# A change to a kernel

A Trainium2 kernel in raw Bass. Each change is traced through the code before it is run; then its result is given, and at the end why.

## The inputs

From the reference program:

~~~python
D_MODEL = 1024
BATCH = 1
SEQ = 2048
DEPTH = 1
SSM_WIDTH = D_MODEL // 2
SSM_GROUP = 16
SSM_GROUPS = SSM_WIDTH // SSM_GROUP
SSM_STATE = 64
SB_HEAD_DIM = 64
SB_WIDTH = D_MODEL // 2
SB_HEADS = SB_WIDTH // SB_HEAD_DIM
MIX_WIDTH = SSM_WIDTH + SB_WIDTH
IN_WIDTH = SSM_WIDTH + 3 * SB_WIDTH
Q_BLOCK = 128
MEM_LEN = 256
XA_HEADS = 4
XA_HEAD_DIM = 128
XA_WIDTH = XA_HEADS * XA_HEAD_DIM
D_FF = 4 * D_MODEL
NORM_EPS = 1e-6
DT_MIN = 1e-3
DT_MAX = 1e-1
kernel_name = "hymba_s5_stickbreaking_block"
_drawn_inputs = setup_inputs
def setup_inputs(seed: int = 0) -> dict:
    key = jax.random.key(seed)
    ks = jax.random.split(key, 32)
    def nrm(k, shape, scale):
        return jax.random.normal(k, shape, jnp.float32) * scale
    def gain(k, shape):
        return 1.0 + 0.01 * jax.random.normal(k, shape, jnp.float32)
    L = DEPTH
    n = jnp.arange(SSM_STATE, dtype=jnp.float32)
    return {
        "x": nrm(ks[0], (BATCH, SEQ, D_MODEL), 1.0),
        "mem": nrm(ks[1], (BATCH, MEM_LEN, D_MODEL), 1.0),
        "g_mix": gain(ks[2], (L, D_MODEL)),
        "w_in": nrm(ks[3], (L, D_MODEL, IN_WIDTH), D_MODEL ** -0.5),
        "ssm_a_re": -0.5 + 0.01 * jax.random.normal(ks[4], (L, SSM_GROUPS, SSM_STATE), jnp.float32),
        "ssm_a_im": jnp.pi * n + 0.01 * jax.random.normal(ks[5], (L, SSM_GROUPS, SSM_STATE), jnp.float32),
        "ssm_log_dt": jax.random.uniform(ks[6], (L, SSM_GROUPS), jnp.float32, math.log(DT_MIN), math.log(DT_MAX)),
        "ssm_b_re": nrm(ks[7], (L, SSM_GROUPS, SSM_STATE, SSM_GROUP), (2 * SSM_GROUP) ** -0.5),
        "ssm_b_im": nrm(ks[8], (L, SSM_GROUPS, SSM_STATE, SSM_GROUP), (2 * SSM_GROUP) ** -0.5),
        "ssm_c_re": nrm(ks[9], (L, SSM_GROUPS, SSM_GROUP, SSM_STATE), 0.5),
        "ssm_c_im": nrm(ks[10], (L, SSM_GROUPS, SSM_GROUP, SSM_STATE), 0.5),
        "ssm_d": nrm(ks[11], (L, SSM_WIDTH), 1.0),
        "ssm_w_glu": nrm(ks[12], (L, SSM_WIDTH, SSM_WIDTH), SSM_WIDTH ** -0.5),
        "sb_g_q": gain(ks[13], (L, SB_HEAD_DIM)),
        "sb_g_k": gain(ks[14], (L, SB_HEAD_DIM)),
        "g_out_ssm": gain(ks[15], (L, SSM_WIDTH)),
        "g_out_sb": gain(ks[16], (L, SB_WIDTH)),
        "w_out": nrm(ks[17], (L, MIX_WIDTH, D_MODEL), MIX_WIDTH ** -0.5),
        "g_xa": gain(ks[18], (L, D_MODEL)),
        "g_mem": gain(ks[19], (L, D_MODEL)),
        "xa_w_q": nrm(ks[20], (L, D_MODEL, XA_WIDTH), D_MODEL ** -0.5),
        "xa_w_kv": nrm(ks[21], (L, D_MODEL, 2 * XA_WIDTH), D_MODEL ** -0.5),
        "xa_g_q": gain(ks[22], (L, XA_HEAD_DIM)),
        "xa_g_k": gain(ks[23], (L, XA_HEAD_DIM)),
        "xa_w_o": nrm(ks[24], (L, XA_WIDTH, D_MODEL), XA_WIDTH ** -0.5),
        "g_mlp": gain(ks[25], (L, D_MODEL)),
        "w_up": nrm(ks[26], (L, D_MODEL, D_FF), D_MODEL ** -0.5),
        "w_down": nrm(ks[27], (L, D_FF, D_MODEL), D_FF ** -0.5),
    }
def setup_inputs(seed=0):
    import zlib
    import numpy as np
    out = dict(_drawn_inputs(seed))
    spreads = {}
    factors = {'g_mix': 6.438,
     'ssm_a_re': 8.0,
     'sb_g_q': 8.0,
     'sb_g_k': 8.0,
     'g_out_ssm': 8.0,
     'g_out_sb': 8.0,
     'g_xa': 8.0,
     'g_mem': 8.0,
     'xa_g_q': 8.0,
     'xa_g_k': 8.0,
     'g_mlp': 7.411}
    for name, (base, spread) in spreads.items():
        noise = np.random.default_rng([zlib.crc32(name.encode()), seed]).standard_normal(out[name].shape)
        drawn = base * np.exp(spread * noise) if base else spread * noise
        out[name] = __import__('jax').numpy.asarray(drawn.astype(out[name].dtype))
    for name, factor in factors.items():
        out[name] = (out[name] * factor).astype(out[name].dtype)
    return out
~~~

## The kernel

This version passes the check below. Parts that the changes do not touch are left out, as marked.

~~~python
import math
from contextlib import ExitStack, contextmanager
from concourse import mybir
F32 = mybir.dt.float32
F32R = mybir.dt.float32r
BF16 = mybir.dt.bfloat16
I32 = mybir.dt.int32
ALU = mybir.AluOpType
ACT = mybir.ActivationFunctionType
AX_X = mybir.AxisListType.X
P = 128
BANK = 512
D_MODEL = 1024
SEQ = 2048
# ... lines 15 to 19 left out
HEAD = 64
SB_WIDTH = HEADS * HEAD
# ... lines 22 to 25 left out
D_FF = 4096
# ... lines 27 to 29 left out
CHUNKS = SEQ // SUB
DMA = 16
# ... lines 32 to 72 left out
def input_projection(nc, x, g_mix, w_in, g_q, g_k, u_dram, q_dram, k_dram, v_dram):
    ROWS = 256
    STEPS = SEQ // ROWS
    with ExitStack() as ctx:
        def sb(name, shape, dt=F32):
            return ctx.enter_context(nc.sbuf_tensor("p_" + name, shape, dt))
        def ps(name, shape):
            return ctx.enter_context(nc.psum_tensor("p_" + name, shape, F32))
# ... lines 81 to 85 left out
        gq_row = sb("gq_row", [P, 2, HEAD])
# ... lines 87 to 93 left out
        qs = sb("qs", [P, 2, HEADS, 2, HEAD])
# ... lines 95 to 100 left out
        acc = [ps(f"acc{i}", [P, BANK]) for i in range(4)]
# ... lines 102 to 134 left out
        def steps(eng, body):
            with eng.Fori(0, STEPS - 2, 2) as c:
                body(c, 0, True)
                body(c + 1, 1, True)
            body(STEPS - 2, 0, True)
            body(STEPS - 1, 1, False)
        @block.sync
        def _(sp):
# ... lines 143 to 159 left out
            def body(c, b, more):
                if more:
                    load_x(c + 1)
                def store_qk(n):
                    row = c * ROWS + n // 2 * P
                    sp.wait_ge(qk_out.sem, qk_out.at(c, n + 1))
                    sp.dma_start((q_dram, k_dram)[n % 2][:, :, row:row + P].rearrange("h d t -> d h t"),
                                 qt[:, n % 2, :, :]).then_inc(qk_stored[n % 2].sem, DMA)
                def store_v(j):
                    row = c * ROWS + j * P
                    sp.wait_ge(copied.sem, copied.at(c, j + 1))
                    sp.dma_start(v_dram[row:row + P, :], v_out[:, j, :]).then_inc(v_stored[j].sem, DMA)
# ... lines 172 to 187 left out
            for c in range(STEPS):
                body(c, c % 2, c < STEPS - 1)
            for tally in SYNC_TALLIES:
                sp.wait_ge(tally.sem, tally.at(STEPS - 1, tally.per))
        @block.gpsimd
        def _(pool):
# ... lines 194 to 197 left out
            def body(c, b, more):
                for j in range(2):
                    for n in (2 * j, 2 * j + 1):
                        pool.wait_ge(qk_normed.sem, qk_normed.at(c, n + 1))
                        view = qn[:, n % 2, :].rearrange("p (h d) -> p h d", h=HEADS)
                        gain = gq_row[:, n % 2, None, :].to_broadcast([P, HEADS, HEAD])
# ... lines 204 to 292 left out
        def _(dve):
# ... lines 294 to 320 left out
            def norm_qk(c, j):
# ... lines 322 to 325 left out
                rsqrt_mean(dve, link, qstat[:, 0, :], HEAD, qstat[:, 1, :], qstat[:, 2, :], qstat[:, 3, :])
                for n in (2 * j, 2 * j + 1):
                    dve.wait_ge(qk_lo.sem, qk_lo.at(c - 1, n + 3) if n < 2 else qk_lo.at(c, n - 1))
                    scale = qstat[:, 2, (n % 2) * HEADS:(n % 2 + 1) * HEADS]
                    dve.tensor_tensor(qn[:, n % 2, :].rearrange("p (h d) -> p h d", h=HEADS),
                                      acc[ACC(c_par, (0, 1, 3, 4)[n])][:, :].rearrange("p (h d) -> p h d", h=HEADS),
                                      scale[:, :, None].to_broadcast([P, HEADS, HEAD]), ALU.mult
# ... lines 333 to 352 left out
        def _(pe):
# ... lines 354 to 361 left out
                mm.then_inc(h_turned.sem, 1)
            def turn_qk(c, n):
                pe.wait_ge(qk_lo.sem, qk_lo.at(c, n + 1))
                pe.wait_ge(qk_out.sem, qk_out.at(c - 1, 4) if n == 0 else qk_out.at(c, n))
                for h in range(HEADS):
                    mm = pe.transpose(tq_ps[:, h, :], qs[:, n % 2, h, :, :].rearrange("p s d -> p (s d)"), ident[:, :])
                mm.then_inc(qk_turned.sem, 1)
            def await_bank(c, n):
                prev, cc = n - 4, c
                if prev < 0:
                    prev, cc = prev + 10, c - 1
                if prev in (0, 1, 3, 4):
                    pe.wait_ge(qk_normed.sem, qk_normed.at(cc, (0, 1, 3, 4).index(prev) + 1))
                else:
                    pe.wait_ge(copied.sem, copied.at(cc, (2, 5, 6, 7, 8, 9).index(prev) + 1))
            def rows_product(c, b, n):
                j, kind = n // 3, n % 3
                await_bank(c, n)
                pe.wait_ge(w_split, 4 * (kind + 1))
                cols = slice(SSM_WIDTH * (kind + 1), SSM_WIDTH * (kind + 2))
                rows = slice(j * P, (j + 1) * P)
                out = acc[ACC(b, n)][:, :]
                for k in range(KC):
                    pe.matmul(out, ht_hi[b][:, k, rows], w_hi[:, k, cols], start=(k == 0), stop=False)
                    pe.matmul(out, ht_hi[b][:, k, rows], w_lo[:, k, cols], start=False, stop=False)
                    mm = pe.matmul(out, ht_lo[b][:, k, rows], w_hi[:, k, cols], start=False, stop=(k == KC - 1))
                mm.then_inc(product.sem, 1)
            def feature_product(c, b, f):
                await_bank(c, 6 + f)
                pe.wait_ge(w_split, W_PIECES)
                cols = slice(f * P, (f + 1) * P)
                out = acc[ACC(b, 6 + f)][:, 0:ROWS]
                for k in range(KC):
                    pe.matmul(out, w_hi[:, k, cols], ht_hi[b][:, k, :], start=(k == 0), stop=False)
                    pe.matmul(out, w_hi[:, k, cols], ht_lo[b][:, k, :], start=False, stop=False)
                    mm = pe.matmul(out, w_lo[:, k, cols], ht_hi[b][:, k, :], start=False, stop=(k == KC - 1))
                mm.then_inc(product.sem, 1)
            turn_h(0, 0)
            turn_h(0, 1)
            def body(c, b, more):
                pe.wait_ge(h_hi.sem, h_hi.at(c, 2))
                pe.wait_ge(h_lo.sem, h_lo.at(c, 2))
                rows_product(c, b, 0)
                rows_product(c, b, 1)
                rows_product(c, b, 2)
                if more:
                    turn_h(c + 1, 0)
                rows_product(c, b, 3)
                turn_qk(c, 0)
                rows_product(c, b, 4)
                turn_qk(c, 1)
                rows_product(c, b, 5)
                if more:
                    turn_h(c + 1, 1)
                feature_product(c, b, 0)
                feature_product(c, b, 1)
                turn_qk(c, 2)
                feature_product(c, b, 2)
                turn_qk(c, 3)
                feature_product(c, b, 3)
            steps(pe, body)
def W_PIECE(n):
    part = (n // 4 + 1) % 4
    return 2 * (n % 4), slice(part * 512, (part + 1) * 512)
def ACC(parity, n):
    return (10 * parity + n) % 4
def attention_units():
    units = []
    for i in range(SEQ // P):
        tiles = i + 1
        if tiles <= 8:
            units.append((i, 0, tiles * P, True, True))
        else:
            cut = tiles // 2
            units.append((i, cut * P, tiles * P, True, False))
            units.append((i, 0, cut * P, False, True))
    return units
def stick_breaking(nc, q_dram, k_dram, v_dram, yt_dram, ahead):
    BLOCKS = SEQ // P
    HALF = SEQ // 2
# ... lines 442 to 447 stand in the diff
    PER_STEP = N // STEPS
    ONS, WS, WTS = 3, 3, 4
    TURN_LAG, COPY_LAG, GATHER_LAG, Y_LAG = 2, 4, 4, 7
    with ExitStack() as ctx:
        def sb(name, shape, dt=F32):
            return ctx.enter_context(nc.sbuf_tensor("a_" + name, shape, dt))
        sem = ctx.enter_context(semaphores(nc, "a_"))
# ... lines 455 to 462 stand in the diff
        wt = [sb(f"wt{b}", [P, WIDE // P, P]) for b in range(WTS)]
        one = sb("one", [P, 1])
        ident = sb("ident", [P, P])
        ident16 = sb("ident16", [P, P], BF16)
        never16 = sb("never16", [P, P], BF16)
        z_ps = [ctx.enter_context(nc.psum_tensor(f"a_ps_z{b}", [P, WIDE], F32)) for b in range(2)]
        wt_ps = [ctx.enter_context(nc.psum_tensor(f"a_ps_wt{b}", [P, BANK], F32)) for b in range(2)]
        y_ps = [ctx.enter_context(nc.psum_tensor(f"a_ps_y{b}", [P, BANK], F32)) for b in range(2)]
        ahead_loaded = sem("ahead_loaded")
        constants = sem("constants")
        ones_ready = sem("ones_ready")
        q_loaded = [sem(f"q_loaded{h}") for h in range(2)]
        k_loaded = [sem(f"k_loaded{h}") for h in range(2)]
        v_loaded = [sem(f"v_loaded{h}") for h in range(2)]
        y_stored = [sem(f"y_stored{h}") for h in range(2)]
        scored = sem("scored")
        sig_on = sem("sig_on")
        sig_off = sem("sig_off")
        scanned = sem("scanned")
        weighed = sem("weighed")
        turned = sem("turned")
        copied_a = sem("copied_a")
        copied_d = sem("copied_d")
        gathered = sem("gathered")
        y_copied = sem("y_copied")
        groups = [(m, t0, min(4, (s[4] - s[3]) // P - t0)) for m, s in enumerate(SLOTS)
                  for t0 in range(0, (s[4] - s[3]) // P, 4)]
        first_group = [next(i for i, g in enumerate(groups) if g[0] == m) for m in range(N)] + [len(groups)]
        by_act = [g % 3 != 2 for g in range(len(groups))]
        acts_before = [sum(by_act[:g]) for g in range(len(groups) + 1)]
        blocks_of = [s * BLOCKS + i for s, a, i, *_ in SLOTS]
        final_slot = [max(m for m in range(N) if blocks_of[m] == n) for n in range(STEPS * BLOCKS)]
        block = ctx.enter_context(nc.Block())
        def wait(eng, of, count):
            if count > 0:
                eng.wait_ge(of, count)
        def wait_copied(eng, g):
            wait(eng, copied_a, acts_before[g + 1])
            wait(eng, copied_d, g + 1 - acts_before[g + 1])
        @block.sync
        def _(sp):
            def load_half(s, half):
                cols = slice(half * HALF, (half + 1) * HALF)
                r = (2 * s + half) % 3
                if s > 0:
                    scores_of_q = final_slot[(s - 1) * BLOCKS + (BLOCKS // 2 - 1 if half == 0 else BLOCKS - 1)] + 1
                    wait(sp, scored, scores_of_q)
                for a in range(2):
                    sp.dma_start(q2[a][:, cols].bitcast(F32), q_dram[2 * s + a, :, cols]).then_inc(q_loaded[half], DMA)
                step_out = s - 1 if half else s - 2
                wait(sp, scored, (step_out + 1) * PER_STEP)
                for a in range(2):
                    for dst, part in ((k2_hi[a][r], 0), (k2_lo[a][r], 1)):
                        for copy in range(2):
                            sp.dma_start(dst[copy * HEAD:(copy + 1) * HEAD, :].bitcast(F32),
                                         k_dram[2 * s + a, part * HEAD:(part + 1) * HEAD, cols]).then_inc(k_loaded[half], DMA)
# ... lines 519 to 530 stand in the diff
            for s in range(STEPS):
                store_half(s, 0)
                if s + 1 < STEPS:
                    load_half(s + 1, 0)
# ... lines 535 to 542 stand in the diff
            pool.wait_ge(constants, 2)
            pool.tensor_copy(ident16[:, :], ident[:, :]).then_inc(constants, 1)
            pool.memset(never16[:, :], 0.0).then_inc(constants, 1)
            pool.wait_ge(constants, 4)
            pool.affine_select(out=never16[:, :], in_=never16[:, :], compare_op=ALU.is_gt, fill=-1e30, base=0,
                               pattern=[[-1, P]], channel_multiplier=1).then_inc(constants, 1)
            for m, (s, a, i, k0, k1, first, last) in enumerate(SLOTS):
                at = SEQ - (i + 1) * P
                pool.wait_ge(scanned, m + 1)
                pool.wait_ge(sig_on, m + 1)
                if m >= WS:
                    pool.wait_ge(turned, first_group[m - WS + 1])
                pool.tensor_tensor(w[m % WS][:, 0:k1 - k0], on[m % ONS][:, 0:k1 - k0],
                                   left[a][i % 2][:, at + k0 + 1:at + k1 + 1], ALU.mult).then_inc(weighed, 1)
        @block.scalar
        def _(act):
            def sigmoids(m):
                s, a, i, k0, k1, first, last = SLOTS[m]
                z = z_ps[m % 2][:, 0:k1 - k0]
                act.wait_ge(scored, m + 1)
                if m >= ONS:
                    act.wait_ge(weighed, m - ONS + 1)
                act.activation(on[m % ONS][:, 0:k1 - k0], z, ACT.Sigmoid, scale=SCALE).then_inc(sig_on, 1)
                act.activation(z, z, ACT.Sigmoid, scale=-SCALE).then_inc(sig_off, 1)
            def copies(m):
                for g in range(first_group[m], first_group[m + 1]):
                    if by_act[g]:
                        _, t0, n = groups[g]
                        act.wait_ge(turned, g + 1)
                        if m >= WTS:
                            act.wait_ge(gathered, m - WTS + 1)
                        act.activation(wt[m % WTS][:, t0:t0 + n, :], wt_ps[g % 2][:, 0:n * P].rearrange("p (t q) -> p t q", q=P),
                                       ACT.Copy).then_inc(copied_a, 1)
            for m in range(N + COPY_LAG):
                if m < N:
                    sigmoids(m)
                if m >= COPY_LAG:
                    copies(m - COPY_LAG)
        @block.vector
        def _(dve):
            for a in range(2):
# ... lines 584 to 590 stand in the diff
                dve.wait_ge(sig_off, m + 1)
                if blocks_of[m] >= 2:
                    dve.wait_ge(weighed, final_slot[blocks_of[m] - 2] + 1)
                if not first:
                    dve.wait_ge(scanned, m - 1)
                dve.tensor_tensor_scan(left[a][i % 2][:, at + k0:at + k1][:, ::-1], z_ps[m % 2][:, 0:k1 - k0][:, ::-1],
                                       one[:, 0:1].to_broadcast([P, k1 - k0]),
                                       1.0 if first else left[a][i % 2][:, at + k1:at + k1 + 1],
                                       ALU.mult, ALU.bypass).then_inc(scanned, 1)
            def copies(m):
                for g in range(first_group[m], first_group[m + 1]):
                    if not by_act[g]:
                        _, t0, n = groups[g]
                        dve.wait_ge(turned, g + 1)
                        if m >= WTS:
                            dve.wait_ge(gathered, m - WTS + 1)
                        dve.tensor_copy(wt[m % WTS][:, t0:t0 + n, :],
                                        wt_ps[g % 2][:, 0:n * P].rearrange("p (t q) -> p t q", q=P)
# ... lines 609 to 619 stand in the diff
                if COPY_LAG <= m < N + COPY_LAG:
                    copies(m - COPY_LAG)
                if m < N:
                    scan(m)
# ... lines 624 to 629 stand in the diff
                    half = i // (BLOCKS // 2)
                    pe.wait_ge(q_loaded[half], (s + 1) * 2 * DMA)
                    pe.wait_ge(k_loaded[half], (s + 1) * 8 * DMA)
                if m >= 2:
                    pe.wait_ge(scanned, m - 1)
                c0 = k0
                while c0 < k1:
                    c1 = min(c0 + BANK - (c0 - k0) % BANK, k1, (c0 // HALF + 1) * HALF)
                    r = (2 * s + c0 // HALF) % 3
                    cols = slice(c0 % HALF, c0 % HALF + c1 - c0)
                    out = z_ps[m % 2][:, c0 - k0:c1 - k0]
                    diagonal = first and c1 == k1
                    opens = (c0 - k0) % BANK == 0
                    closes = c1 == k1 or (c1 - k0) % BANK == 0
                    pe.matmul(out, q2[a][:, i * P:(i + 1) * P], k2_hi[a][r][:, cols], start=opens, stop=False)
                    mm = pe.matmul(out, q2[a][:, i * P:(i + 1) * P], k2_lo[a][r][:, cols], start=False, stop=closes and not diagonal)
                    if diagonal:
                        mm = pe.matmul(z_ps[m % 2][:, k1 - P - k0:k1 - k0], ident16[:, :], never16[:, :],
                                       start=False, stop=True)
                    c0 = c1
                mm.then_inc(scored, 1)
            def turn(m):
                pe.wait_ge(weighed, m + 1)
                for g in range(first_group[m], first_group[m + 1]):
                    _, t0, n = groups[g]
                    if g >= 2:
                        wait_copied(pe, g - 2)
                    for t in range(n):
                        mm = pe.transpose(wt_ps[g % 2][:, t * P:(t + 1) * P], w[m % WS][:, (t0 + t) * P:(t0 + t + 1) * P],
                                          ident[:, :])
                    mm.then_inc(turned, 1)
            def gather(m):
                s, a, i, k0, k1, first, last = SLOTS[m]
                wait_copied(pe, first_group[m + 1] - 1)
# ... lines 664 to 675 stand in the diff
            score(1)
            for m in range(N + GATHER_LAG):
                if m + 2 < N:
                    score(m + 2)
                if TURN_LAG <= m < N + TURN_LAG:
                    turn(m - TURN_LAG)
                if m >= GATHER_LAG:
                    gather(m - GATHER_LAG)
def ssm_scan(nc, a_re, a_im, log_dt, b_re, b_im, c_re, c_im, u_dram, y_dram):
    PC = SSM_STATE
    G = SSM_GROUPS
    C = SSM_GROUP
    LEVELS = int(math.log2(CHUNKS))
    with ExitStack() as ctx:
        def sb(name, shape, dt=F32):
            return ctx.enter_context(nc.sbuf_tensor("s_" + name, shape, dt))
        def ps(name, shape):
            return ctx.enter_context(nc.psum_tensor("s_ps_" + name, shape, F32))
        sem = ctx.enter_context(semaphores(nc, "s_"))
        ident = sb("ident", [P, P])
        swap = sb("swap", [P, P])
        a_rows = sb("a_rows", [G, 2, 2, PC])
        lam = sb("lam", [P, 2, G])
        dt = sb("dt", [P, G])
        num = sb("num", [P, 16, G])
        sgn = sb("sgn", [P, 1])
        abar = sb("abar", [P, 2, G])
        coef = sb("coef", [P, 2, G])
        pw = sb("pw", [P, SUB + 1, 2, G])
        dbl = sb("dbl", [P, LEVELS, 2, G])
        b_in = sb("b_in", [P, 2, G, C])
        bb = sb("bb", [P, 2, G, C])
        c_rows = sb("c_rows", [P, 4, 3, PC])
        cc = sb("cc", [P, 2, G * C])
        t_in = sb("t_in", [P, G, SUB, C])
        mat_out = sb("mat_out", [P, G, SUB + 1, C])
        mat_in = sb("mat_in", [P, G, P])
        kern = sb("kern", [C, G, P])
        mat_within = sb("mat_within", [P, G, P])
        scratch = sb("scratch", [P, G, C])
        pool_scratch = [sb(f"pool_scratch{i}", [P, G, C]) for i in range(2)]
        cross = scratch[:, :, :].rearrange("p g c -> p (g c)").rearrange("p (n a g) -> p n a g", a=2, g=G)
        scratch2 = sb("scratch2", [P, G, C])
        u = sb("u", [P, G, CHUNKS])
        a_mat = [sb(f"a_mat{b}", [P, 2, LEVELS, P]) for b in range(4)]
        turned_part = sb("turned_part", [P, LEVELS, P])
        plain_part = [sb(f"plain_part{b}", [P, LEVELS, P]) for b in range(2)]
        s = [sb(f"s{b}", [P, 2, CHUNKS]) for b in range(4)]
        y = [sb(f"y{b}", [P, 2, CHUNKS]) for b in range(2)]
        bank = [ps(f"bank{i}", [P, BANK]) for i in range(8)]
        consts = sem("consts")
        params_in = sem("params_in")
        u_in = sem("u_in")
        dve_link = sem("dve_link")
        params_turned = sem("params_turned")
        params_read = sem("params_read")
        angles = sem("angles")
        sines = sem("sines")
        powers = sem("powers")
        in_rows = sem("in_rows")
        out_rows = sem("out_rows")
        out_rows_p = sem("out_rows_p")
        in_turned = sem("in_turned")
        in_copied = sem("in_copied")
        kern_made = sem("kern_made")
        kern_copied = sem("kern_copied")
        cleared = sem("cleared")
        within_in = sem("within_in")
        PAIRS = G // 2
        plain_ready = sem("plain_ready")
        turned_ready = sem("turned_ready")
        a_ready = sem("a_ready")
        v_made = sem("v_made")
        term_made = [sem(f"term_made{i}") for i in range(2)]
        s_ready = [sem(f"s_ready{i}") for i in range(2)]
        y_made = sem("y_made")
        y_copied = sem("y_copied")
        y_stored = [sem(f"y_stored{i}") for i in range(2)]
        STEP = LEVELS + 1
        POOL_POWERS = range(SUB // 2 + 1, SUB + 1)
        block = ctx.enter_context(nc.Block())
        @block.sync
        def _(sp):
            for part, src in ((0, a_re), (1, a_im)):
                for copy in range(2):
                    sp.dma_start(a_rows[:, part, copy, :], src).then_inc(params_in, DMA)
# ... lines 762 to 766 left out
            for part, src in enumerate((c_re, c_im, c_re)):
                sp.dma_start(c_rows[:, :, part, :], src.rearrange("(s g) c p -> (g c) s p", s=4)).then_inc(params_in, DMA)
# ... lines 769 to 777 left out
            for p in range(PAIRS):
                sp.wait_ge(y_copied, p + 1)
                for i in range(2):
                    g = 2 * p + i
                    sp.dma_start(y_dram[g * C:(g + 1) * C, :, :].rearrange("c l n -> l c n"), y[p % 2][:, i, :]
                                 ).then_inc(y_stored[p % 2], DMA)
            for b in range(2):
                sp.wait_ge(y_stored[b], PAIRS * DMA)
# ... lines 786 to 822 left out
        def _(act):
# ... lines 824 to 844 left out
            for p in range(PAIRS):
# ... lines 846 to 849 left out
                if p >= 2:
                    act.wait_ge(y_stored[p % 2], p // 2 * 2 * DMA)
                act.activation(y[p % 2][:, :, :], bank[2 + p % 2][:, :].rearrange("p (g n) -> p g n", g=2),
                               ACT.Copy).then_inc(y_copied, 1)
# ... lines 854 to 983 left out
        def _(pe):
            pe.wait_ge(consts, 2)
            pe.wait_ge(params_in, 12 * DMA)
            for part in range(2):
                pe.transpose(bank[0][:, part * G:(part + 1) * G], a_rows[:, part, :, :].rearrange("g a p -> g (a p)"),
# ... lines 989 to 1029 left out
            def make_y(p):
                pe.wait_ge(s_ready[p % 2], (p // 2 + 1) * STEP)
                if p >= 2:
                    pe.wait_ge(y_copied, p - 1)
# ... lines 1034 to 1054 left out
class MixInputs:
    ROWS = 512
# ... lines 1057 to 1061 left out
    def __init__(self, nc, ctx, x, u_dram, y_ssm_dram, d_skip, w_glu, g_ssm, g_sb, w_out):
        def sb(name, *shape):
            return ctx.enter_context(nc.sbuf_tensor("n_" + name, [P, *shape], F32))
# ... lines 1065 to 1080 left out
    def load_x(self, sp, c, j, done):
        row = c * self.ROWS + j * P
        sp.dma_start(self.xt[:, j, :], self.x[row:row + P, :]).then_inc(done, DMA)
# ... lines 1084 to 1101 left out
def mix_heads(nc, first, yt_dram, x1_dram):
    ROWS, TILES, NF, RAW, W_GLU = first.ROWS, first.TILES, first.NF, first.RAW, first.W_GLU
    STEPS = SEQ // ROWS
    PRODUCTS = 2 * TILES
    with ExitStack() as ctx:
        def sb(name, shape, dt=F32):
            return ctx.enter_context(nc.sbuf_tensor("m_" + name, shape, dt))
        def ps(name, shape):
            return ctx.enter_context(nc.psum_tensor("m_ps_" + name, shape, F32))
# ... lines 1111 to 1132 left out
        glu_ps = [ps(f"glu{i}", [P, BANK]) for i in range(2)]
        sum_ps = ps("sum", [P, BANK])
# ... lines 1135 to 1166 left out
        def w_piece(n):
            if n < W_GLU:
                rows = slice(2 * n, 2 * n + 2)
# ... lines 1170 to 1174 left out
        def _(sp):
# ... lines 1176 to 1184 left out
            def load_ys(c):
# ... lines 1186 to 1191 left out
                sp.dma_start(ys[:, :, :], yt_dram[:, c * ROWS:(c + 1) * ROWS].rearrange("(f p) r -> p f r", p=P)
# ... lines 1193 to 1201 left out
            for c in range(STEPS):
                more = c + 1 < STEPS
                if more:
                    load_ys(c + 1)
                for j in range(TILES):
                    if j == 1 and c + 2 < STEPS:
                        load_uy(c + 2)
                    row = c * ROWS + j * P
                    sp.wait_ge(added.sem, added.at(c, TILES + j + 1))
                    sp.dma_start(x1_dram[row:row + P, :], xt[:, j, :]).then_inc(stored[j].sem, DMA)
# ... lines 1212 to 1215 left out
            for tally in stored:
                sp.wait_ge(tally.sem, tally.at(STEPS - 1, DMA))
        @block.gpsimd
        def _(pool):
# ... lines 1220 to 1222 left out
            with pool.Fori(0, STEPS) as c:
# ... lines 1224 to 1237 left out
        def _(act):
# ... lines 1239 to 1292 left out
            with act.Fori(0, STEPS - 1) as c:
                body(c, True)
            body(STEPS - 1, False)
        @block.vector
        def _(dve):
# ... lines 1298 to 1345 left out
            def add(c, i, count=None):
                half, j = i // TILES, i % TILES
                if i == 0:
                    dve.wait_ge(normed.sem, normed.at(c, 1))
                if half == 0:
# ... lines 1351 to 1354 left out
                dve.scalar_tensor_tensor(xt[:, j, :], mix_ps[i % 2][:, :], norm[:, half, j:j + 1], xt[:, j, :],
# ... lines 1356 to 1368 left out
            with dve.Fori(0, STEPS - 1) as c:
                body(c, True)
            body(STEPS - 1, False)
        @block.tensor
        def _(pe):
# ... lines 1374 to 1380 left out
            def glu(c, f):
                pe.wait_ge(g_low.sem, g_low.at(c, NF))
                pe.wait_ge(gated.sem, gated.at(c, f - 1) if f >= 2 else gated.at(c - 1, f + 3))
                cols = slice(f * P, (f + 1) * P)
# ... lines 1385 to 1388 left out
            def sums(c):
                pe.wait_ge(folded.sem, folded.at(c, 4))
                pe.wait_ge(normed.sem, normed.at(c - 1, 1))
                for half, squares in enumerate((y2_sq, ys_sq)):
                    for j in range(TILES):
                        mm = pe.matmul(sum_ps[:, half * TILES + j:half * TILES + j + 1], squares[:, 0, j * P:(j + 1) * P],
                                       ones[:, :], start=True, stop=True)
                mm.then_inc(summed.sem, 1)
            def product(c, i, hi, lo, rows):
                pe.wait_ge(added.sem, added.at(c, i - 1) if i >= 2 else added.at(c - 1, PRODUCTS - 1 + i))
                base = i // TILES * NF
                for o in range(2):
                    cols = slice(o * BANK, (o + 1) * BANK)
# ... lines 1402 to 1405 left out
            def body(c, more):
                pe.wait_ge(y2_low.sem, y2_low.at(c, NF))
                for j in range(TILES):
                    product(c, j, y2_hi, y2_lo, slice(j * P, (j + 1) * P))
# ... lines 1410 to 1412 left out
                for j in range(TILES):
                    if more:
                        glu(c + 1, j)
                    product(c, TILES + j, ys_hi, ys_lo, slice(j * P, (j + 1) * P))
# ... lines 1417 to 1420 left out
            with pe.Fori(0, STEPS - 1) as c:
                body(c, True)
            body(STEPS - 1, False)
def cross_attention(nc, x1_dram, mem, g_xa, g_mem, w_q, w_kv, g_q, g_k, w_o, x2_dram, x2_sums):
    TILES = 4
    STEPS = SEQ // (P * TILES)
# ... lines 1427 to 1431 left out
    with ExitStack() as ctx:
        def sb(name, shape, dt=F32):
            return ctx.enter_context(nc.sbuf_tensor("x_" + name, shape, dt))
        def ps(name, shape):
            return ctx.enter_context(nc.psum_tensor("x_ps_" + name, shape, F32))
# ... lines 1437 to 1474 left out
        q_ps = ps("q", [P, BANK])
# ... lines 1476 to 1509 left out
        PIECES = ([("kv", 0, k) for k in TWOS] + [("q", 0, k) for k in TWOS] + [("kv", 1, k) for k in TWOS]
                  + [("o", 0, k) for k in range(H)])
        NP = KC // 2
        def w_piece(n):
            what, half, k = PIECES[n]
            if what == "kv":
                src = w_kv[k * P:(k + 2) * P, half * XA_WIDTH:(half + 1) * XA_WIDTH].rearrange("(o p) f -> p o f", p=P)
# ... lines 1517 to 1525 left out
        def pipeline(eng, stage, lags, before, link=None):
# ... lines 1527 to 1532 left out
            with eng.Fori(1, STEPS - 1) as c:
# ... lines 1534 to 1538 left out
            if link:
                link.begin((STEPS - 2) * LINKS + n0)
            for j in range(TILES + trail):
                stage(STEPS - 1, j, False)
# ... lines 1543 to 1551 left out
        def _(sp):
# ... lines 1553 to 1574 left out
            T = STEPS * TILES
# ... lines 1576 to 1597 left out
            store_sums(STEPS - 1)
            sp.wait_ge(sums_stored.sem, sums_stored.at(STEPS - 1, DMA))
            for i in range(2):
                sp.wait_ge(stored[i].sem, stored[i].at(STEPS - 1, TILES // 2 * DMA))
# ... lines 1602 to 1605 left out
        def _(act):
# ... lines 1607 to 1631 left out
            def prepare_v_and_o():
                for n in range(2 * NP, 4 * NP):
                    split(n)
                    if n == 4 * NP - 2:
                        for j in range(MT):
                            act.wait_ge(kv_made, MT + j + 1)
                            act.activation(v[:, j, :], x_ps[:, j * BANK:(j + 1) * BANK], ACT.Copy).then_inc(kv_read, 1)
# ... lines 1639 to 1685 left out
        def _(dve):
# ... lines 1687 to 1701 left out
            for n in range(NP):
                split(n)
                if n == 1:
                    for j in range(MT):
                        dve.wait_ge(mem_high, j + 1)
                        rows = slice(j * P, (j + 1) * P)
# ... lines 1708 to 1780 left out
        def _(pe):
# ... lines 1782 to 1796 left out
            def memory_products(half):
                for j in range(MT):
                    rows = slice(j * P, (j + 1) * P)
                    for k in range(KC):
                        mm = three_passes(x_ps[:, j * BANK:(j + 1) * BANK], memt_hi[:, k, rows], memt_lo[:, k, rows],
# ... lines 1802 to 1822 left out
            def stage(c, j, edge):
# ... lines 1824 to 1853 left out
                if here(c, j, 2, edge):
# ... lines 1855 to 1857 left out
                    for o in range(2):
                        cols = slice(o * BANK, (o + 1) * BANK)
# ... lines 1860 to 1877 left out
def mlp(nc, x2_dram, x2_sums, g_mlp, w_up, w_down, out):
    ROWS = 1024
    CHUNKS2 = SEQ // ROWS
    TILES = ROWS // P
    FB = 256
    S = FB // P
    BLOCKS = D_FF // FB
    HALVES = ROWS // BANK
    U = HALVES * S
    XT = 4
    LAST = CHUNKS2 * BLOCKS - 1
    with ExitStack() as ctx:
        def sb(name, shape, dt=F32):
            return ctx.enter_context(nc.sbuf_tensor("f_" + name, shape, dt))
        def ps(name, shape):
            return ctx.enter_context(nc.psum_tensor("f_ps_" + name, shape, F32))
# ... lines 1894 to 1905 left out
        act_f = sb("act_f", [P, 2, BANK])
# ... lines 1907 to 1909 left out
        stat = sb("stat", [P, 4, SEQ // P])
        up_ps = [ps(f"up{i}", [P, BANK]) for i in range(2)]
# ... lines 1912 to 1939 left out
        def program(eng, prologue, up, down, boundary):
            prologue()
            for chunk in range(CHUNKS2):
                b0 = chunk * BLOCKS
                up(b0, 0, True)
                with eng.Fori(b0, b0 + BLOCKS - 2, 2) as b:
# ... lines 1946 to 1948 left out
                for par in range(BLOCKS - 2, BLOCKS - 1):
# ... lines 1950 to 1953 left out
        def _(sp):
# ... lines 1955 to 1958 left out
            def load_up(b):
                if b:
                    sp.wait_ge(up_split.sem, up_split.at(b - 1, S))
                sp.dma_start(up_raw[:, :, :], w_up[:, b % BLOCKS * FB:(b % BLOCKS + 1) * FB].rearrange("(k p) f -> p k f", p=P)
                             ).then_inc(up_loaded, DMA)
            def load_down(b):
                if b:
                    sp.wait_ge(down_split.sem, down_split.at(b - 1, S))
                sp.dma_start(down_raw[:, :, :], w_down[b % BLOCKS * FB:(b % BLOCKS + 1) * FB, :].rearrange("(s p) f -> p s f", p=P)
                             ).then_inc(down_loaded, DMA)
            def load_y(chunk, t):
                row = chunk * ROWS + t * P
                sp.dma_start(y[:, t, :], x2_dram[row:row + P, :]).then_inc(y_loaded[t], DMA)
            def store_y(chunk, t):
                row = chunk * ROWS + t * P
                sp.wait_ge(added.sem, added.at((chunk + 1) * BLOCKS - 1, t + 1))
                sp.dma_start(out[row:row + P, :], y[:, t, :]).then_inc(stored[t], DMA)
# ... lines 1976 to 1989 left out
            for b in range(2, LAST + 1):
                load_up(b)
                load_down(b - 1)
                if b == BLOCKS + 1:
# ... lines 1994 to 2011 left out
        def _(act):
            for t in (up_high, down_high, relued, a_high):
                t.start(act)
            def high_h(n):
                act.wait_ge(h_turned, n + 1)
                if n >= TILES:
                    act.wait_ge(up_made.sem, up_made.at(BLOCKS - 1, ((n - TILES) * P // BANK + 1) * S))
# ... lines 2019 to 2034 left out
            def up(b, par, first):
                for u in range(U):
# ... lines 2037 to 2045 left out
                    cols = slice(u // S * BANK, (u // S + 1) * BANK)
                    act.activation(a_hi[par][:, u % S, cols], act_f[:, u % 2, :], ACT.Copy).then_inc(a_high.sem, 1)
            def down(b, par, last):
                pass
            def boundary(chunk):
                b = (chunk + 1) * BLOCKS - 1
# ... lines 2052 to 2058 left out
        def _(dve):
# ... lines 2060 to 2068 left out
            def low_h(n):
                dve.wait_ge(h_high, n + 1)
                t = n % TILES
                cols = slice(t * P, (t + 1) * P)
# ... lines 2073 to 2097 left out
            def up(b, par, first):
                for u in range(U):
# ... lines 2100 to 2107 left out
                    cols = slice(u // S * BANK, (u // S + 1) * BANK)
                    dve.tensor_tensor(a_lo[par][:, u % S, cols], act_f[:, u % 2, :], a_hi[par][:, u % S, cols].bitcast(F32),
                                      ALU.subtract).then_inc(a_low.sem, 1)
            def down(b, par, last):
                for t in range(TILES):
                    add(b, t, False, chunk_now)
            def boundary(chunk):
                nonlocal chunk_now
                b = (chunk + 1) * BLOCKS - 1
# ... lines 2117 to 2136 left out
        def _(pe):
# ... lines 2138 to 2151 left out
            def up(b, par, first):
                for u in range(U):
                    half, s = u // S, u % S
                    if first:
                        base = b // BLOCKS * TILES
                        if s == 0:
                            pe.wait_ge(h_low, base + (half + 1) * TILES // 2)
                        if half == 0:
                            turn_h(base + TILES // 2 + s)
                    if half == 0:
                        pe.wait_ge(up_split.sem, up_split.at(b, s + 1))
                    pe.wait_ge(a_squared.sem, a_squared.at(b - 1, U + u - 1) if u < 2 else a_squared.at(b, u - 1))
                    rows, cols = slice(half * BANK, (half + 1) * BANK), slice(s * P, (s + 1) * P)
# ... lines 2165 to 2173 left out
            def down_tile(b, par, t):
                pe.wait_ge(added.sem, added.at(b - 1, TILES + t - 1) if t < 2 else added.at(b, t - 1))
                rows = slice(t * P, (t + 1) * P)
                for half in range(2):
                    cols = slice(half * BANK, (half + 1) * BANK)
# ... lines 2179 to 2184 left out
            def down(b, par, last):
# ... lines 2186 to 2189 left out
            def boundary(chunk):
                b = (chunk + 1) * BLOCKS - 1
# ... lines 2192 to 2200 left out
def decoder_block(nc, t, out):
# ... lines 2202 to 2204 left out
    q = scratch("q", HEADS, P, SEQ)
    k = scratch("k", HEADS, P, SEQ)
    v = scratch("v", SEQ, SB_WIDTH)
    y_ssm = scratch("y_ssm", SSM_WIDTH, SUB, CHUNKS)
    y_sb = scratch("y_sb", SB_WIDTH, SEQ)
    x1 = scratch("x1", SEQ, D_MODEL)
    x2 = scratch("x2", SEQ, D_MODEL)
    x2_sums = scratch("x2_sums", P, SEQ // P)
# ... lines 2213 to 2225 left out
def kernel(**inputs):
# ... lines 2227 to 2235 left out
    out = nc.dram_tensor("out", (1, SEQ, D_MODEL), F32, kind="ExternalOutput").ap()
# ... lines 2237 to 2239 left out
~~~

## The check

Each version is built for the chip and then run in the instruction-level simulator with its race detector on. The run must end, and the outputs must be finite and agree with the reference within bounds. A version can fail by a data race, a semaphore race, a deadlock, NaN or inf, wrong values, a read of memory that it has not written, or a refusal by the build. The simulator fills memory that was never written with NaN and refuses most reads of bytes that still belong to an earlier tile. The race detector takes semaphore waits and drains, with what follows from them, as order. Queue order serves between TensorE's matmuls and transposes, except in the row-tile case below; on another engine it does not order a compute instruction's write after an earlier compute instruction's read, whatever the distance. It also counts as data races, when nothing orders them, two engines on one PSUM bank and 32-partition quadrant, reads included; two matmuls from different row tiles of one tiling mode into one bank and quadrant; and two Pool instructions in which different Q7 cores both read or both write the same 16 partitions, the cores being counted from each operand's start partition. A wait on an engine's compute instruction covers its earlier compute instructions. Most reads of SBUF or PSUM bytes last written under another tensor's name are refused, padding included.

## Change 1, to the kernel above

~~~diff
--- before.py
+++ after.py
@@ -442,6 +442,7 @@
     STEPS = HEADS // 2
     SCALE = HEAD ** -0.5
     WIDE = 1024
+    TALL = 3 * HEAD // 2
     UNITS = attention_units()
     SLOTS = [(s, a, *u) for s in range(STEPS) for u in UNITS for a in range(2)]
     N = len(SLOTS)
@@ -455,8 +456,8 @@
         q2 = [sb(f"q2_{a}", [P, SEQ], F32R) for a in range(2)]
         k2_hi = [[sb(f"k2_hi{a}{r}", [P, HALF], F32R) for r in range(3)] for a in range(2)]
         k2_lo = [[sb(f"k2_lo{a}{r}", [P, HALF], F32R) for r in range(3)] for a in range(2)]
-        v = [[sb(f"v{a}{r}", [P, BLOCKS // 2, HEAD]) for r in range(3)] for a in range(2)]
-        yt = sb("yt", [P, SEQ])
+        v = [[sb(f"v{a}{r}", [P, BLOCKS * HEAD // 2 + HEAD // 2]) for r in range(3)] for a in range(2)]
+        yt = [sb(f"yt{a}", [HEAD, 2, BANK]) for a in range(2)]
         on = [sb(f"on{b}", [P, WIDE]) for b in range(ONS)]
         left = [[sb(f"left{a}{b}", [P, SEQ + 1]) for b in range(2)] for a in range(2)]
         w = [sb(f"w{b}", [P, WIDE]) for b in range(WS)]
@@ -519,12 +520,15 @@
                 wait(sp, gathered, (step_out + 1) * PER_STEP)
                 for a in range(2):
                     h = 2 * s + a
-                    sp.dma_start(v[a][r][:, :, :], v_dram[cols, h * HEAD:(h + 1) * HEAD].rearrange("(i p) d -> p i d", p=P)
-                                 ).then_inc(v_loaded[half], DMA)
+                    sp.dma_start(v[a][r][:, 0:BLOCKS * HEAD // 2].rearrange("p (i d) -> p i d", d=HEAD),
+                                 v_dram[cols, h * HEAD:(h + 1) * HEAD].rearrange("(i p) d -> p i d", p=P)).then_inc(v_loaded[half], DMA)
             def store_half(s, half):
-                cols = slice(half * HALF, (half + 1) * HALF)
-                wait(sp, y_copied, s * BLOCKS + (half + 1) * BLOCKS // 2)
-                sp.dma_start(yt_dram[s * P:(s + 1) * P, cols], yt[:, cols]).then_inc(y_stored[half], DMA)
+                for part in (2 * half, 2 * half + 1):
+                    wait(sp, y_copied, 2 * (s * BLOCKS + (part + 1) * 4))
+                    for a in range(2):
+                        h = 2 * s + a
+                        sp.dma_start(yt_dram[h * HEAD:(h + 1) * HEAD, part * BANK:(part + 1) * BANK], yt[a][:, part % 2, :]
+                                     ).then_inc(y_stored[part % 2], DMA)
             load_half(0, 0)
             load_half(0, 1)
             ahead.load_first(sp, ahead_loaded)
@@ -535,8 +539,8 @@
                     load_half(s + 1, 1)
                 store_half(s, 1)
             sp.wait_ge(ahead_loaded, ahead.FIRST_LOADS * DMA)
-            for half in range(2):
-                sp.wait_ge(y_stored[half], STEPS * DMA)
+            for part in range(2):
+                sp.wait_ge(y_stored[part], 2 * STEPS * 2 * DMA)
         @block.gpsimd
         def _(pool):
             fill_identity(pool, ident[:, :], constants)
@@ -584,7 +588,10 @@
                 for b in range(2):
                     dve.memset(left[a][b][:, SEQ:SEQ + 1], 1.0).then_inc(ones_ready, 1)
             dve.memset(one[:, :], 1.0).then_inc(ones_ready, 1)
-            dve.wait_ge(ones_ready, 5)
+            for a in range(2):
+                for r in range(3):
+                    dve.memset(v[a][r][:, BLOCKS * HEAD // 2:], 0.0).then_inc(ones_ready, 1)
+            dve.wait_ge(ones_ready, 11)
             def scan(m):
                 s, a, i, k0, k1, first, last = SLOTS[m]
                 at = SEQ - (i + 1) * P
@@ -609,11 +616,13 @@
                                         ).then_inc(copied_d, 1)
             def copy_y(m):
                 s, a, i, k0, k1, first, last = SLOTS[m]
-                if last and a == 1:
+                if last:
+                    part = s * 4 + i // 4
                     dve.wait_ge(gathered, m + 1)
-                    if s > 0:
-                        dve.wait_ge(y_stored[i // (BLOCKS // 2)], s * DMA)
-                    dve.tensor_copy(yt[:, i * P:(i + 1) * P], y_ps[i % 2][:, 0:P]).then_inc(y_copied, 1)
+                    if part >= 2:
+                        dve.wait_ge(y_stored[part % 2], part // 2 * 2 * DMA)
+                    half = slice(i % 2 * P, (i % 2 + 1) * P)
+                    dve.tensor_copy(yt[a][:, part % 2, i % 4 * P:(i % 4 + 1) * P], y_ps[a][0:HEAD, half]).then_inc(y_copied, 1)
             for m in range(N + Y_LAG):
                 if m >= Y_LAG:
                     copy_y(m - Y_LAG)
@@ -624,6 +633,7 @@
         @block.tensor
         def _(pe):
             pe.wait_ge(constants, 5)
+            pe.wait_ge(ones_ready, 11)
             def score(m):
                 s, a, i, k0, k1, first, last = SLOTS[m]
                 if i in (0, BLOCKS // 2) and first:
@@ -664,12 +674,13 @@
                 if first:
                     if i in (0, BLOCKS // 2):
                         pe.wait_ge(v_loaded[i // (BLOCKS // 2)], (s + 1) * 2 * DMA)
-                    wait(pe, y_copied, blocks_of[m] - 1)
+                    wait(pe, y_copied, 2 * (blocks_of[m] - 2) + a + 1)
                 tiles = (k1 - k0) // P
                 for t in range(tiles):
                     tile = k0 // P + t
                     half, row = tile // (BLOCKS // 2), tile % (BLOCKS // 2)
-                    mm = pe.matmul(y_ps[i % 2][a * HEAD:(a + 1) * HEAD, 0:P], v[a][(2 * s + half) % 3][:, row, :],
+                    cols = slice(row * HEAD, row * HEAD + TALL)
+                    mm = pe.matmul(y_ps[a][0:TALL, i % 2 * P:(i % 2 + 1) * P], v[a][(2 * s + half) % 3][:, cols],
                                    wt[m % WTS][:, t, :], start=(first and t == 0), stop=(last and t == tiles - 1))
                 mm.then_inc(gathered, 1)
             score(0)
~~~

### Trace

**Step 1. The hunks in order.**
- `TALL = 3 * HEAD // 2` = 96, a new row count for the y product.
- `v` becomes `[P, 544]` (8·64 + 32). `yt` becomes two `[64, 2, 512]` tensors.
- `load_half` writes `v[...][:, 0:512]`. `store_half` stores four parts per step from `yt[a][:, part % 2, :]`, two DMAs each, on `y_stored[part % 2]`.
- The final SP wait is `2 * STEPS * 2 * DMA`.
- DVE adds six memsets of the v padding, and `ones_ready` goes to 11.
- `copy_y` now runs for both heads and reads `y_ps[a][0:HEAD, half]`, with `half` chosen by `i % 2`.
- PE waits for `ones_ready` 11.
- `gather` waits `2 * (blocks_of[m] - 2) + a + 1` and writes `y_ps[a][0:96, i % 2 * P ...]`. The banks are now chosen by head, and the columns inside a bank by block parity.

**Step 2. Space and shapes.**
v grows by 32·4 = 128 bytes in each of six tensors, 768 bytes in all. yt keeps 2·1024·4 = 8192 bytes per partition. The total includes the unseen `MixInputs` tensors, so it cannot be formed, and the growth is small. PSUM holds z 4 banks, wt 2 and y 2, so 8 as before. The tallest operand slice is row 7: columns 448 to 544, exactly the end of v.

**Step 3. Is the 96-column stationary operand legal and written?**
The output starts at partition 0 and has 96 rows and 128 fp32 columns, inside one 2 KiB bank. For row 0 to 6 the extra 32 columns belong to the next tile of the same half. PE waits `v_loaded[half]` for `(s + 1) * 2 * DMA`, which covers the whole half. For row 7 they are padding, zeroed by `dve.memset(v[a][r][:, BLOCKS * HEAD // 2:], 0.0)`. The increments are 4 + 1 + 6 = 11, matching `pe.wait_ge(ones_ready, 11)`. The DMA never touches columns 512 to 543. Rows 64 to 95 of the product are finite and never read, since `copy_y` takes `0:HEAD`. Nothing fails here.

**Step 4. The yt ring and its stores.**
Here `part = s * 4 + i // 4`. Part 0 is copied with no wait. Part 2 waits `y_stored[0]` ≥ 1·2·16 = 32, which is the two DMAs of part 0. Part 4 waits 64, and part 15 waits `y_stored[1]` ≥ 7·32 = 224. The stores wait `y_copied` at 2·(s·16 + (part + 1)·4): 8 for part 0, 128 for the last. Each (block, head) pair gives one increment, 4 steps · 16 · 2 = 128. The last SP wait is 2·4·2·16 = 256, and 8 parts of each parity times 32 give 256. A part's DMAs on a semaphore start only after copies that waited for the previous part's full count, so no mixed count arises.

**Step 5. Can the SP order block?**
SP stores parts 0 and 1, then `load_half(1, 0)`, then `load_half(1, 1)`, which waits for all gathers of step 0. Those gathers need copies of blocks up to 13, and the copies of parts 2 and 3 need stores of parts 0 and 1, already issued. Part 4 needs part 2's store, which follows once `load_half(1, 1)` has been issued. No cycle.

**Step 6. Accumulation bits within one y bank.**
Both block parities of head a now share bank `y_ps[a]`. The PSUM page of the Trainium skill says a first matmul clears the bits of the whole bank on the quadrants it writes. Could block n+1 open while block n of that head is unfinished? For i ≥ 8, the slots are (i, upper, a=0), (i, upper, a=1), (i, lower, a=0), (i, lower, a=1), then block i+1. For each head a block's last matmul precedes the next block's first in PE order. Only bits are cleared, not data, so the finished half keeps its values.

**Step 7. Does the gather wait keep PE out of the bank while DVE reads it?**
The block n, head a copy brings `y_copied` to 2n + a + 1. The gather of block n waits 2(n − 2) + a + 1, the copy of block n − 2, which protects the same columns. But block n − 1 of the same head lies in the same bank, in the other 128 columns, and its copy is not covered. Before the change, block n − 1 was in the other bank.

Take s = 0. Slots 0 and 1 are block 0, heads 0 and 1; slots 2 and 3 are block 1. `copy_y(0)` reads `y_ps[0][0:64, 0:128]`. `gather(2)` writes `y_ps[0][0:96, 128:256]`, with the wait count 2·(1 − 2) + 0 + 1 = −1, and `wait` emits nothing for it. The two touch quadrants 0 and 1 of one bank.

**Step 8. Does some other chain order them?**
On DVE, iteration 6 holds `copies(2)` then `scan(6)`, and iteration 7 begins with `copy_y(0)`. On PE, `gather(2)` is in iteration 6, after `score(8)` and `turn(4)`.
- `score(8)` waits `scanned` ≥ 7, that is `scan(6)`, which stands before `copy_y(0)`.
- `turn(4)`: slots 0 to 7 have one group each, so it waits for group 2, a DVE copy from iteration 6, also before `copy_y(0)`.
- `gather(2)` waits `wait_copied` for group 2, the same.
- `weighed` ≥ 5 comes from scans up to 4.

So nothing puts `copy_y(0)` before `gather(2)`. In the other direction, `copy_y(0)` waits only `gathered` ≥ 1, which is `gather(0)`. DVE's earlier waits reach `scored` ≥ 7 through `scan(6)`, which is PE iteration 4. `gather(2)` is later still, so that direction is open as well.

**Step 9. A later trip.**
With two-group slots, `turn(m+4)` waits for groups of slot m+3. When one of these is a DVE copy, it stands after `copy_y(m)` in iteration m+7, so some later pairs become ordered by accident. That does not help slots 0 and 2. Both follow `scan(6)` closely, one on each engine, so real overlap is plausible too.

**Step 10. Weighing.**
The v padding, the ring counts, the accumulation bits and the SP order close. What remains is PE writing bank `y_ps[0]`, quadrants 0 and 1, while DVE may read the same bank and quadrants, with no wait either way. The disjoint columns do not help: the PSUM page of the Trainium skill has a different address in the same bank and quadrant still collide. It is met in the first step of attention, on every schedule the detector judges by waits. The forecast is a data race.

Verdict before the run: it fails with a data race (chance of passing: 4 in 100).

### Result

The version failed with a data race.

~~~text
PsumBankConflict: PSUM bank conflict (core 0): PE WRITE(a_ps_y0) and the earlier DVE READ(a_ps_y0) both use PSUM bank 6, partitions 0-31, and nothing orders them: the earlier instruction is DVE instruction #728 and engine PE is only synchronized with DVE instructions through #727.
Prior Instruction I-7560 : DVE TensorCopy wait:S[a_gathered]>=1 out=[dt.float32@a_yt0_set:[[1024, 64], [1, 128]]] in=[dt.float32@a_ps_y0_set:[[512, 64], [1, 128]]]  update:S[a_y_copied]++1
Current Instruction I-8955 :  PE Matmult wait:S[a_copied_d]>=1 out=[dt.float32@a_ps_y0_set+128:[[512, 96], [1, 128]]] in=[dt.float32@a_wt2_set:[[1024, 128], [1, 128]], dt.float32@a_v00_set:[[544, 128], [1, 96]]] start_tensor_calc=True stop_tensor_calc=False tile_size=(128, 128) tile_position=(0, 0) 
  Fi
~~~

## Trying a fix

Step 7 found this fault: DVE instruction #728 is `copy_y(0)`, and the matmult is `gather(2)`. Both use PSUM bank 6, `a_ps_y0`, while PE is synchronized only through #727. The `gather` wait must count block n − 1 of the same head; the message ends cut.

~~~diff
--- before.py
+++ after.py
@@ -675,5 +675,5 @@
                     if i in (0, BLOCKS // 2):
                         pe.wait_ge(v_loaded[i // (BLOCKS // 2)], (s + 1) * 2 * DMA)
-                    wait(pe, y_copied, 2 * (blocks_of[m] - 2) + a + 1)
+                    wait(pe, y_copied, 2 * (blocks_of[m] - 1) + a + 1)
                 tiles = (k1 - k0) // P
                 for t in range(tiles):
~~~

For block n the count becomes 2(n − 1) + a + 1, exactly the previous block's copy of that head. The new risk is a deadlock: `gather(m)` now awaits `copy_y(m - 2)`. That copy needs only `gathered` at m − 1 and DVE work through `scan(m + 4)`, whose score stands in PE iteration m + 2. The stores that it may await are issued before `load_half` blocks on step s. The chain closes, leaving mainly a hidden second fault. Chance of passing: 93 in 100.

The patched version passed the check.

The run confirms that the patch closes the fault under the check; the patched version was not run on a chip. It cures the fault, since PE now opens a block only after DVE has copied that head's previous block. Both column halves stay. What it gives up is the overlap of a head's copy with the same head's next product. No other printed place needs mending.

## Why change 1 failed

The deciding rule is that two engines on one PSUM bank and quadrant collide even at disjoint columns. The check applies it, and the PSUM page of the Trainium skill measures it on trn2: an overlap raises error 1004 and mostly gives the reader wrong data. A chip would be harmed whenever the two overlap; how often is not run.

Before the change, `y_ps[i % 2]` and `wait(pe, y_copied, blocks_of[m] - 1)` covered the last copy from the same bank.

The trace in hindsight. Step 7 decided the case with the count −1, and step 8 closed the side routes. Step 2 left the space total open because of unseen tensors; the build and the run settle it. The v padding of step 3 and the yt ring of step 4 stand unchanged in the patched version.

Step 5 counts copies of blocks up to 13, which is what the gathers' own wait asks. Queue order already needed block 14: `gather(47)` stands after `score(53)`, which waits for `scan(51)`, and DVE issues that after `copy_y(43)`. The repaired wait asks for block 14 as well. Its part 3 awaits only the store of part 1, already issued, so the conclusion holds.

The patched version keeps the two column halves, but each half is copied before the head's next block opens, so step 6's remark that a finished half keeps its values is no longer relied on. Step 9's remark that later pairs are ordered by accident was not run.

To carry over. When a change moves alternating PSUM buffers from separate banks into column halves of one bank, recount each reuse wait against the last reader of the whole bank and quadrant, not the last reader of the same columns, starting with the first trips where the count is zero or negative.
